# A change to a kernel

A Trainium2 kernel in Tile. Each change is traced through the code before it is run; then its result is given, and at the end why.

## The inputs

From the reference program:

~~~python
D_MODEL = 1024
BATCH = 1
SEQ = 256
DEPTH = 2
CHUNK = 64
N_A = DEPTH // 2
N_B = DEPTH - N_A
D_FF = 2816
GMLP_WIDTH = 4 * D_MODEL
GMLP_HALF = GMLP_WIDTH // 2
GMLP_WINDOW = 128
GMLP_GROUPS = 8
GMLP_GROUP_DIM = GMLP_HALF // GMLP_GROUPS
N_HEADS = 16
HEAD_DIM = D_MODEL // N_HEADS
LEFT_CHUNKS = 8
BAND = (LEFT_CHUNKS + 1) * CHUNK
LEFT_PAD = LEFT_CHUNKS * CHUNK
MAX_REL = 4 * CHUNK
N_REL = (CHUNK - 1) + MAX_REL + 1
ALPHA = (2.0 * DEPTH) ** 0.25
BETA = (8.0 * DEPTH) ** -0.25
LN_EPS = 1e-5
N_MOD = 9
kernel_name = "hybrid_gmlp_yoco_chunk_attention_encoder"
_drawn_inputs = setup_inputs
def setup_inputs(seed: int = 0) -> dict:
    key = jax.random.key(seed)
    ks = jax.random.split(key, 24)
    D = D_MODEL
    f32 = jnp.float32
    nrm = lambda k, shape: jax.random.normal(k, shape, dtype=f32)
    v_scale = jnp.concatenate([jnp.ones((D,), f32), jnp.full((D,), BETA, f32)])
    return {
        "x": nrm(ks[0], (BATCH, SEQ, D)),
        "c": nrm(ks[1], (BATCH, D)),
        "w_ada": nrm(ks[2], (DEPTH, D, N_MOD * D)) * (0.1 * D ** -0.5),
        "b_ada": nrm(ks[3], (DEPTH, N_MOD * D)) * 0.01,
        "ln_g": 1.0 + 0.01 * nrm(ks[4], (DEPTH, 3, D)),
        "ln_b": 0.01 * nrm(ks[5], (DEPTH, 3, D)),
        "ffn_gu": nrm(ks[6], (DEPTH, 2, D, 2 * D_FF)) * D ** -0.5,
        "ffn_down": nrm(ks[7], (DEPTH, 2, D_FF, D)) * (BETA * D_FF ** -0.5),
        "gmlp_w_in": nrm(ks[8], (N_A, D, GMLP_WIDTH)) * D ** -0.5,
        "gmlp_b_in": 0.01 * nrm(ks[9], (N_A, GMLP_WIDTH)),
        "gmlp_ln_g": 1.0 + 0.01 * nrm(ks[10], (N_A, GMLP_HALF)),
        "gmlp_ln_b": 0.01 * nrm(ks[11], (N_A, GMLP_HALF)),
        "gmlp_w_s": nrm(ks[12], (N_A, GMLP_GROUPS, GMLP_WINDOW, GMLP_WINDOW)) * (0.5 * GMLP_WINDOW ** -0.5),
        "gmlp_b_s": 1.0 + 0.01 * nrm(ks[13], (N_A, GMLP_GROUPS, GMLP_WINDOW)),
        "gmlp_w_out": nrm(ks[14], (N_A, GMLP_HALF, D)) * (BETA * GMLP_HALF ** -0.5),
        "w_ada_kv": nrm(ks[15], (D, 2 * D)) * (0.1 * D ** -0.5),
        "b_ada_kv": 0.01 * nrm(ks[16], (2 * D,)),
        "w_kv": nrm(ks[17], (D, 2 * D)) * D ** -0.5 * v_scale[None, :],
        "attn_w_q": nrm(ks[18], (N_B, D, D)) * D ** -0.5,
        "attn_rel_bias": 0.5 * nrm(ks[19], (N_B, N_HEADS, N_REL)),
        "attn_w_o": nrm(ks[20], (N_B, D, D)) * (BETA * D ** -0.5),
    }
def setup_inputs(seed=0):
    import zlib
    import numpy as np
    out = dict(_drawn_inputs(seed))
    spreads = {}
    factors = {'b_ada': 8.0,
     'gmlp_b_in': 8.0,
     'gmlp_ln_g': 64.0,
     'gmlp_ln_b': 64.0,
     'gmlp_b_s': 54.774,
     'w_ada_kv': 5.077,
     'b_ada_kv': 27.216,
     'attn_rel_bias': 4.599}
    for name, (base, spread) in spreads.items():
        noise = np.random.default_rng([zlib.crc32(name.encode()), seed]).standard_normal(out[name].shape)
        drawn = base * np.exp(spread * noise) if base else spread * noise
        out[name] = __import__('jax').numpy.asarray(drawn.astype(out[name].dtype))
    for name, factor in factors.items():
        out[name] = (out[name] * factor).astype(out[name].dtype)
    return out
~~~

## The kernel

This version passes the check below.

~~~python
from contextlib import ExitStack
import concourse.bass as bass
import concourse.tile as tile
from concourse import mybir
from concourse.masks import make_identity
from concourse._compat import with_exitstack
F32 = mybir.dt.float32
F32R = mybir.dt.float32r
AF = mybir.ActivationFunctionType
ALU = mybir.AluOpType
AX = mybir.AxisListType
P = 128
D = 1024
SEQ = 256
NT = SEQ // P
KD = D // P
D_FF = 2816
GH = 2048
NG = 8
NH = 16
HD = 64
CH = 64
NREL = 320
RELW = 384
ALPHA = 4.0 ** 0.25
EPS = 1e-5
NEG = -1.0e30
HALVES = (0, 512, 1024)
ENDS = [HALVES, (0, 512, 768, 1024)]
N_RAW = 6
N_UNIT = 11
N_BIG = 18
LAG_A = 3
LAG_H = (4.5, 5)
LAG_H2 = 2
LAG_R = ((18, 22), (18, 22))
LAG_S = 1
LAG_HL = 2
LAG_K = 8
LAG_W = 8
LAG_T = 1.5
LAG_V = ((5, 8, 28, 32), (5, 9, 30, 36))
AHEAD = 6
AHEAD_H = 8
LAG_G = 8
N_WARM = (6, 28)
COLS = [(0, 1), (0, 0), (0, 4), (0, 3), (0, 7), (0, 6), (1, 1), (1, 0), ("kv", 1), ("kv", 0),
        (1, 4), (1, 3), (1, 7), (1, 6)]
N_MODS = len(COLS)
COLS += [(l, m) for l in range(2) for m in (2, 5, 8)]
SUMS = [(0, 2), (0, 4), (0, 3), (0, 5), (0, 7), (0, 6), (0, 8), (1, 1), (1, 0), ("kv", 1), ("kv", 0),
        (1, 2), (1, 4), (1, 3), (1, 5), (1, 7), (1, 6), (1, 8)]
@with_exitstack
def encoder_kernel(ctx, tc, a, out):
    nc = tc.nc
    ET = mybir.EngineType
    PSUM = bass.MemoryType.PSUM
    pool = lambda name, bufs, **kw: ctx.enter_context(tc.tile_pool(name=name, bufs=bufs, **kw))
    const = pool("const", 1)
    rawp = pool("rawp", N_RAW)
    unitp = pool("unitp", N_UNIT)
    htp = pool("htp", 8)
    bigp = pool("bigp", N_BIG)
    xp = pool("xp", 1)
    rowp = pool("rowp", 1)
    gatep = pool("gatep", 2)
    dramp = pool("dramp", 2, space=bass.MemoryType.DRAM)
    sgp = pool("sgp", 5)
    ap_ = pool("ap", 4)
    bcp = pool("bcp", 2)
    smp = pool("smp", 4)
    modp = pool("modp", 6)
    ps = pool("ps", 6, space=PSUM)
    pt = pool("pt", 2, space=PSUM)
    uid = [0]
    def nm(s):
        uid[0] += 1
        return f"{s}_{uid[0]}"
    c_row = const.tile([P, D], F32, name="c_row")
    c_raw = const.tile([P, KD], F32, name="c_raw")
    nc.sync.dma_start(out=c_raw, in_=a["c"].rearrange("o (p j) -> (o p) j", j=KD))
    X = [xp.tile([P, D], F32, name=f"X{t}") for t in range(NT)]
    c_act = const.tile([P, KD], F32, name="c_act")
    bcol = const.tile([P, len(COLS), KD], F32, name="bcol")
    ident = const.tile([P, P], F32, name="ident")
    make_identity(nc, ident)
    nc.scalar.activation(c_act, c_raw, AF.Silu)
    mhalf = const.tile([P, 1], F32, name="mhalf")
    nc.vector.memset(mhalf, -0.5)
    lncols = const.tile([P, 2, 6, KD], F32, name="lncols")
    bs_sb = const.tile([P, NG], F32, name="bs_sb")
    wsT = const.tile([P, NG, P], F32, name="wsT")
    def load_first():
        nc.sync.dma_start(out=bcol, in_=a["b_cols"])
        for sl in (slice(0, N_MODS, 2), slice(N_MODS, None)):
            nc.gpsimd.tensor_scalar(bcol[:, sl], bcol[:, sl], 1.0, None, op0=ALU.add)
    def load_x(t):
        nc.sync.dma_start(out=X[t], in_=a["x"][t * P:(t + 1) * P, :])
    def load_small():
        nc.sync.dma_start(out=lncols, in_=a["lncols"])
        nc.sync.dma_start(out=bs_sb, in_=a["b_sT"])
        nc.sync.dma_start(out=wsT, in_=a["w_sT"])
        nc.gpsimd.memset(wsT[CH:P, :, 0:CH], 0.0)
    def load_raw(srcs, p=None, tag="raw"):
        raw = (p or rawp).tile([P, D], F32, tag=tag, name=nm("raw"))
        for view, src in srcs(raw):
            nc.sync.dma_start(out=view, in_=src)
        count["loads"] += 1
        return raw
    def load_col(ci, j):
        return load_raw(lambda raw: [(raw, a["w_cols"][ci, j * P:(j + 1) * P, :])])
    def column(ci, j, m, raw):
        nc.vector.tensor_tensor_reduce(out=raw, in0=raw, in1=c_row, scale=1.0,
                                       scalar=bcol[:, ci, j:j + 1], op0=ALU.mult, op1=ALU.add,
                                       accum_out=m[:, j:j + 1])
    mods = {}
    count = {"loads": 0}
    vec = {}
    def sum_step(key, j):
        ci = COLS.index(key)
        if j == 0:
            vec[key] = modp.tile([P, KD], F32, tag="mod", name=nm("mod"))
        column(ci, j, vec[key], load_col(ci, j))
        if j == KD - 1:
            if ci < N_MODS:
                mods[key] = vec[key]
            else:
                finish_gate(key, vec[key])
    gates = []
    def finish_gate(key, m):
        if key[1] != 5:
            nc.vector.tensor_scalar(m, m, 0.5, None, op0=ALU.mult)
        row = dramp.tile([1, D], F32, tag="grow", name=nm("grow"))
        nc.gpsimd.dma_start(out=row.rearrange("o (p j) -> (o p) j", j=KD), in_=m)
        def load():
            g = gatep.tile([P, D], F32, tag="gate", name=nm("gate"))
            nc.sync.dma_start(out=g, in_=row.partition_broadcast(P))
            mods[key] = g
        gates.append((count["loads"] + LAG_G, load))
    def load_gates(all_=False):
        while gates and (all_ or count["loads"] >= gates[0][0]):
            gates.pop(0)[1]()
    sums = [(key, j) for key in SUMS for j in range(KD)]
    ada = {"rate": [(0.0, 0.0)], "credit": 0.0}
    def pump(n, quiet):
        left, rate = ada["rate"][0]
        if not quiet:
            ada["credit"] = min(ada["credit"] + n * rate, 2.0)
        if len(ada["rate"]) > 1:
            ada["rate"][0] = (left - n, rate)
            if left - n <= 0:
                ada["rate"].pop(0)
    def run_sums(full):
        if sums and ada["credit"] >= (2.0 if full else 1.0):
            ada["credit"] -= 1.0
            sum_step(*sums.pop(0))
    def need(*keys):
        while any(k in [k_ for k_, _ in sums] for k in keys):
            sum_step(*sums.pop(0))
    stream = []
    part_ = {}
    ready = {}
    now = {"hi": 0, "lo": 0, "freed": 0, "ahead": 0, "first": 0, "n": 1, "ticks": 1.0, "at": 0.0,
           "next": 0}
    def prep_hi():
        n = now["hi"]
        raw = load_raw(stream[n])
        hi = unitp.tile([P, D], F32R, tag="hi", name=nm("hi"))
        nc.scalar.copy(hi, raw)
        part_[n] = raw, hi
        now["hi"] += 1
    def prep_lo():
        n = now["lo"]
        if n == now["hi"]:
            prep_hi()
        raw, hi = part_.pop(n)
        lo = unitp.tile([P, D], F32R, tag="lo", name=nm("lo"))
        nc.vector.tensor_tensor(lo, raw, hi.bitcast(F32), op=ALU.subtract)
        ready[n] = hi, lo
        now["lo"] += 1
    def prep(to, soon=0):
        free = min(now["freed"] + N_UNIT, len(stream))
        done_ = now["lo"]
        while now["lo"] < min(soon if now["lo"] > done_ else max(int(to), soon), free):
            prep_lo()
        while now["hi"] < min(now["lo"] + 1, free):
            prep_hi()
        return now["lo"] > done_
    def get(n):
        while now["lo"] <= n:
            prep_lo()
        return ready[n]
    def begin(n, ahead=AHEAD):
        now.update(ahead=ahead, first=now["next"], n=n, ticks=NT * n, at=0.0, next=now["next"] + n)
        return range(now["first"], now["next"])
    def row_units(w, k0, nk, c0=0):
        return [lambda raw, k=k: [(raw, w[k * P:(k + 1) * P, c0:c0 + D])]
                for k in range(k0, k0 + nk)]
    def gu_units(w, c0, wd):
        wv = w.rearrange("k (s f) -> k s f", s=2)
        if wd == 512:
            return [lambda raw, k=k: [(raw.rearrange("p (s n) -> p s n", s=2),
                                       wv[k * P:(k + 1) * P, :, c0:c0 + 512])] for k in range(KD)]
        def two(raw, k):
            rv = raw.rearrange("p (q s n) -> p q s n", q=2, s=2)
            return [(rv[:, q], wv[(k + q) * P:(k + q + 1) * P, :, c0:c0 + 256]) for q in range(2)]
        return [lambda raw, k=k: two(raw, k) for k in range(0, KD, 2)]
    def new_accs(nb):
        return [ps.tile([P, 512], F32, tag="ps", name=nm("acc")) for _ in range(nb)]
    def mm_unit(accs, xs, w, ui, nk, k0=0, ns=None, cuts=HALVES):
        wh, wl = w
        nb = len(accs)
        per = 2 if nb == 1 else 1
        for q in range(per):
            k = k0 + ui * per + q
            xh, xl = xs[k]
            cols = [(accs[s][:, :cuts[q + s + 1] - cuts[q + s]], slice(cuts[q + s], cuts[q + s + 1]))
                    for s in (range(nb) if ns is None else ns)]
            for acc, sl in cols:
                nc.tensor.matmul(acc, lhsT=xh, rhs=wh[:, sl], start=k == 0, stop=False)
                nc.tensor.matmul(acc, lhsT=xh, rhs=wl[:, sl], start=False, stop=False)
            for acc, sl in cols:
                nc.tensor.matmul(acc, lhsT=xl, rhs=wh[:, sl], start=False, stop=k == nk - 1)
    late = []
    def after(n, fn, early=False):
        late.append([n, fn, early])
    def flush():
        while late:
            late.pop(0)[1]()
    def tick(n, soon=0, quiet=False, split=True):
        for e in late:
            e[0] -= n
        due = [e for e in late if e[0] <= 0]
        for e in sorted(due, key=lambda e: not e[2]):
            late.remove(e)
            e[1]()
        now["at"] += n
        full = split and prep(now["first"] + now["ahead"] + now["n"] * now["at"] / now["ticks"], soon)
        pump(n, quiet)
        if not quiet:
            run_sums(full)
        load_gates()
    def gemm_pass(t, xs, units, nk, nb=2, accs=None, k0=0, cuts=HALVES, half=None):
        accs = accs or new_accs(nb)
        for ns in ([[s] for s in range(nb)] if half else [None]):
            share = (cuts[ns[0] + 1] - cuts[ns[0]]) / D if ns else 1
            for i, n in enumerate(units):
                mm_unit(accs, xs, get(n), i, nk, k0, ns, cuts)
                if t == NT - 1 and (not ns or ns[0] == nb - 1):
                    now["freed"] = n + 1
                tick(share, n + 3 if t == 0 else 0, half is not None,
                     half is None or t == 0 or (i % 2 == 1 and i < 6))
            if half:
                half(ns[0], accs[ns[0]])
        return accs
    def split4(src, tiles, then, lag=LAG_S):
        hi, lo = tiles
        nc.scalar.copy(hi, src)
        def second():
            nc.vector.tensor_tensor(lo, src, hi.bitcast(F32), op=ALU.subtract)
            then()
        after(lag, second, True)
    def tiles4(hi, lo, n):
        return [(hi[:, q * P:(q + 1) * P], lo[:, q * P:(q + 1) * P]) for q in range(n)]
    def transpose_split(src, n, p, tag, store):
        tp = pt.tile([P, 512], F32, tag="pt", name=nm("tp"))
        for q in range(n):
            nc.tensor.transpose(tp[:, q * P:(q + 1) * P], src[:, q * P:(q + 1) * P], ident)
        hi = p.tile([P, 512], F32R, tag=tag, name=nm("th"))
        lo = p.tile([P, 512], F32R, tag=tag, name=nm("tl"))
        split4(tp[:, :n * P], (hi[:, :n * P], lo[:, :n * P]),
               lambda: store.extend(tiles4(hi, lo, n)))
    def modulated(tp, A, B, js, p, tag, store, lag):
        w = len(js) * P
        hf = sgp.tile([P, 512], F32, tag="sg", name=nm("hf"))
        for i, j in enumerate(js):
            sl = slice(i * P, (i + 1) * P)
            nc.scalar.activation(hf[:, sl], tp[:, sl], AF.Identity,
                                 bias=B[:, j:j + 1], scale=A[:, j:j + 1])
        hi = p.tile([P, 512], F32R, tag=tag, name=nm("hh"))
        lo = p.tile([P, 512], F32R, tag=tag, name=nm("hl"))
        split4(hf[:, :w], (hi[:, :w], lo[:, :w]),
               lambda: store.extend(tiles4(hi, lo, len(js))), lag)
    def make_h(t, half, mods_):
        js = range(half * 4, half * 4 + 4)
        tp = pt.tile([P, 512], F32, tag="pt", name=nm("hp"))
        for i, j in enumerate(js):
            nc.tensor.transpose(tp[:, i * P:(i + 1) * P], X[t][:, j * P:(j + 1) * P], ident)
        (A, B, p, tag, store), *others = mods_
        modulated(tp, A, B, js, p, tag, store[t], LAG_HL)
        if others:
            xs = bigp.tile([P, 512], F32, tag="b", name=nm("xs"))
            nc.scalar.copy(xs, tp)
        for A, B, p, tag, store in others:
            after(LAG_K, lambda A=A, B=B, p=p, tag=tag, store=store:
                  modulated(xs, A, B, js, p, tag, store[t], LAG_S))
    def affine(scl, shift, ln):
        A = modp.tile([P, KD], F32, tag="A", name=nm("A"))
        B = modp.tile([P, KD], F32, tag="B", name=nm("B"))
        g, b = lncols[:, 0, ln, :], lncols[:, 1, ln, :]
        nc.vector.tensor_tensor(A, scl, g, op=ALU.mult)
        nc.vector.tensor_tensor(B, scl, b, op=ALU.mult)
        nc.vector.tensor_tensor(B, B, shift, op=ALU.add)
        return A, B
    def add_y(t, n, acc, gate, first, cuts):
        if gate not in mods:
            need(gate)
            load_gates(True)
        if waiting[t]:
            flush()
        sl = slice(cuts[n], cuts[n + 1])
        w = sl.stop - sl.start
        tmp = sgp.tile([P, w], F32, tag="sg", name=nm("gy"))
        nc.vector.tensor_tensor(tmp, acc[:, :w], mods[gate][:, sl], op=ALU.mult)
        if first:
            nc.vector.scalar_tensor_tensor(X[t][:, sl], X[t][:, sl], ALPHA, tmp,
                                           op0=ALU.mult, op1=ALU.add)
        else:
            nc.vector.tensor_tensor(X[t][:, sl], X[t][:, sl], tmp, op=ALU.add)
    def pieces(x_, cuts):
        return [x_[:, c0:c1] for c0, c1 in zip(cuts, cuts[1:])]
    class Stats:
        def __init__(self, n):
            self.n = 0
            self.st = smp.tile([P, n, 6], F32, tag=f"st{n}", name=nm("st"))
        def add(self, x_):
            nc.vector.bn_stats(out=self.st[:, self.n, :], in_=x_)
            self.n += 1
        def rstd(self):
            mv = smp.tile([P, 2], F32, tag="mv", name=nm("mv"))
            nc.vector.bn_aggr(out=mv, in_=self.st)
            rs = smp.tile([P, 2], F32, tag="rs", name=nm("rs"))
            nc.vector.tensor_scalar(rs[:, 0:1], mv[:, 1:2], EPS, None, op0=ALU.add)
            nc.gpsimd.tensor_tensor(rs[:, 1:2], rs[:, 0:1], mhalf, op=ALU.pow)
            return mv[:, 0:1], rs[:, 1:2]
    lnrow = {}
    def load_lnrow(ln):
        g = rowp.tile([P, D], F32, tag="lng", name=nm("lng"))
        b = rowp.tile([P, D], F32, tag="lnb", name=nm("lnb"))
        nc.sync.dma_start(out=g, in_=a["ln_g"][ln:ln + 1, :].partition_broadcast(P))
        nc.sync.dma_start(out=b, in_=a["ln_b"][ln:ln + 1, :].partition_broadcast(P))
        lnrow[ln] = (g, b)
    waiting = [[], []]
    def residual_affine(t, ln):
        def part(sl):
            g, b = lnrow[ln]
            nc.vector.tensor_tensor(X[t][:, sl], X[t][:, sl], g[:, sl], op=ALU.mult)
            nc.vector.tensor_tensor(X[t][:, sl], X[t][:, sl], b[:, sl], op=ALU.add)
            waiting[t].remove(sl)
        waiting[t] = [slice(i * 512, (i + 1) * 512) for i in range(2)]
        for lag, sl in zip(LAG_R[t], waiting[t]):
            after(lag, lambda sl=sl: part(sl))
    hT = [[], []]
    hkT = [[], []]
    def end_sublayer(t, stats, ln, nxt):
        mu, rs = stats.rstd()
        for x_ in pieces(X[t], HALVES):
            nc.vector.tensor_scalar(x_, x_, mu, rs, op0=ALU.subtract, op1=ALU.mult)
        hT[t] = []
        after(LAG_H[t], lambda: make_h(t, 0, nxt["mods"]))
        def second():
            make_h(t, 1, nxt["mods"])
            residual_affine(t, ln)
            if t == 0:
                after(LAG_W, lambda: load_lnrow(ln))
        after(LAG_H[t] + LAG_H2, second)
    def last_y(t, gate, first, done, cuts=HALVES):
        stats = Stats(len(cuts) - 1)
        def half(n, acc):
            add_y(t, n, acc, gate, first, cuts)
            stats.add(X[t][:, cuts[n]:cuts[n + 1]])
            if n == len(cuts) - 2:
                done(t, stats)
        return half
    def gu_out(t, accs, wd, aT, lag=LAG_A):
        g, u = accs if wd == 512 else (accs[0][:, :wd], accs[0][:, wd:])
        sg = sgp.tile([P, 512], F32, tag="sg", name=nm("sg"))
        nc.scalar.activation(sg[:, :wd], g, AF.Silu)
        def second():
            av = ap_.tile([P, 512], F32, tag="a", name=nm("a"))
            nc.vector.tensor_tensor(av[:, :wd], u, sg[:, :wd], op=ALU.mult)
            after(lag, lambda: transpose_split(av, wd // P, bigp, "b", aT[t]))
        after(LAG_S, second)
    def gu_part(part, aT):
        for c0, wd in part:
            units = begin(KD if wd == 512 else KD // 2)
            for t in range(NT):
                accs = gemm_pass(t, Later(hT, t), units, KD, nb=wd // 256)
                gu_out(t, accs, wd, aT)
    def first_gu_part(w_gu, part, aT):
        units = [gu_units(w_gu, c0, wd) for c0, wd in part]
        warm = pt.tile([P, 512], F32, tag="pt", name=nm("warm"))
        for i in range(N_WARM[0]):
            nc.tensor.transpose(warm[:, i % 4 * P:(i % 4 + 1) * P], ident, ident)
        for n, copy in enumerate((nc.scalar.copy, nc.vector.tensor_copy)):
            warm = pt.tile([P, 512], F32, tag="pt", name=nm("cps"))
            for q in range(4):
                cj = c_act[:, n * 4 + q:n * 4 + q + 1]
                nc.tensor.transpose(warm[:, q * P:(q + 1) * P], cj.to_broadcast([P, P]), ident)
            copy(c_row[:, n * 512:(n + 1) * 512], warm)
        warm = pt.tile([P, 512], F32, tag="pt", name=nm("warm"))
        for i in range(N_WARM[1]):
            nc.tensor.transpose(warm[:, i % 4 * P:(i % 4 + 1) * P], ident, ident)
        accs = [[new_accs(2) for _ in range(NT)], [new_accs(2)]]
        accs[1].append([pt.tile([P, 512], F32, tag="pt", name=nm("acc")) for _ in range(2)])
        sc, sh = (modp.tile([P, KD], F32, tag="mod", name=nm("mod")) for _ in range(2))
        xT = [rowp.tile([P, D], F32, tag=tag, name=nm("xT")) for tag in ("lng", "lnb")]
        cur = {}
        def tiles(k):
            if k % 2 == 0:
                cur["hf"] = sgp.tile([P, 512], F32, tag="sg", name=nm("hf"))
                cur["hi"] = htp.tile([P, 512], F32R, tag="h", name=nm("hh"))
                cur["lo"] = htp.tile([P, 512], F32R, tag="h", name=nm("hl"))
            sl = slice(k % 2 * SEQ, (k % 2 + 1) * SEQ)
            for t in range(NT):
                s_ = slice(sl.start + t * P, sl.start + (t + 1) * P)
                hT[t].append((cur["hi"][:, s_], cur["lo"][:, s_]))
            return cur["hf"][:, sl], (cur["hi"][:, sl], cur["lo"][:, sl])
        def matmuls(gi, k, w):
            wh, wl = w
            pairs = [(hT[t][k], acc, slice(n * 512, (n + 1) * 512))
                     for t in range(NT) for n, acc in enumerate(accs[gi][t])]
            for (xh, _), acc, sl in pairs:
                nc.tensor.matmul(acc, lhsT=xh, rhs=wh[:, sl], start=k == 0, stop=False)
            for (_, xl), acc, sl in pairs:
                nc.tensor.matmul(acc, lhsT=xl, rhs=wh[:, sl], start=False, stop=False)
            for (xh, _), acc, sl in pairs:
                nc.tensor.matmul(acc, lhsT=xh, rhs=wl[:, sl], start=False, stop=k == KD - 1)
        def halves(srcs):
            raw = load_raw(srcs)
            hi = unitp.tile([P, D], F32R, tag="hi", name=nm("hi"))
            lo = unitp.tile([P, D], F32R, tag="lo", name=nm("lo"))
            nc.scalar.copy(hi, raw)
            def second():
                nc.vector.tensor_tensor(lo, raw, hi.bitcast(F32), op=ALU.subtract)
                return hi, lo
            return second
        def load_x(k, n):
            part = slice(k % 4 * SEQ, (k % 4 + n) * SEQ)
            nc.sync.dma_start(out=xT[k // 4][:, part], in_=a["xT"][:, k // 4, part])
        def modulate(k):
            hf, (hi, lo) = tiles(k)
            nc.scalar.activation(hf, xT[k // 4][:, k % 4 * SEQ:(k % 4 + 1) * SEQ], AF.Identity,
                                 bias=sh[:, k:k + 1], scale=sc[:, k:k + 1])
            nc.scalar.copy(hi, hf)
            return hf, lambda: nc.vector.tensor_tensor(lo, hf, hi.bitcast(F32), op=ALU.subtract)
        raws = [load_col(ci, 0) for ci in range(2)]
        load_first()
        load_x(0, 1)
        raw = load_raw(units[0][0], gatep, "gate")
        for ci, m in enumerate((sc, sh)):
            column(ci, 0, m, raws[ci])
        hf, split_h = modulate(0)
        split_h()
        for t in range(NT):
            for n, acc in enumerate(accs[0][t]):
                nc.tensor.matmul(acc, lhsT=hf[:, t * P:(t + 1) * P], rhs=raw[:, n * 512:(n + 1) * 512],
                                 start=True, stop=False)
        second = halves(units[1][0])
        for k in range(1, KD):
            raws = [load_col(ci, k) for ci in range(2)]
            if k == 1 or k % 2 == 0:
                load_x(k, 1 if k == 1 else 2)
            matmuls(1, k - 1, second())
            first = halves(units[0][k])
            for ci, m in enumerate((sc, sh)):
                column(ci, k, m, raws[ci])
            hf, split_h = modulate(k)
            w = first()
            split_h()
            matmuls(0, k, w)
            second = halves(units[1][k])
        w = second()
        prep(1)
        for t in range(NT):
            gu_out(t, accs[0][t], 512, aT, 5 + t)
        matmuls(1, KD - 1, w)
        tick(2, 3)
        for t in range(NT):
            gu_out(t, accs[1][t], 512, aT, 5 + t)
    class Later:
        def __init__(self, store, t):
            self.store, self.t = store, t
        def __getitem__(self, k):
            if k >= len(self.store[self.t]):
                flush()
            return self.store[self.t][k]
    def down_chunks(nk):
        cut = [0, *range(nk % KD or KD, nk + 1, KD)]
        return list(zip(cut, cut[1:]))
    def down(nk, aT, gate, first, done=None, before_last=None, cuts=(HALVES, HALVES)):
        accs = [None] * NT
        for k0, k1 in down_chunks(nk):
            last = k1 == nk
            units = begin(k1 - k0, AHEAD_H if last and done else AHEAD)
            if last and before_last:
                before_last()
            for t in range(NT):
                half = last_y(t, gate, first, done, cuts[t]) if last and done else None
                accs[t] = gemm_pass(t, Later(aT, t), units, nk, len(cuts[t]) - 1, accs[t], k0,
                                    cuts[t], half)
                if last and not done:
                    for n in range(len(cuts[t]) - 1):
                        add_y(t, n, accs[t][n], gate, first, cuts[t])
    def ffn(l, i, gate, done, before_last, parts, start=None, cuts=(HALVES, HALVES)):
        for pi, part in enumerate(parts):
            aT = [[], []]
            if start and pi == 0:
                first_gu_part(a["ffn_gu"][l, i], part[:2], aT)
                start()
                gu_part(part[2:], aT)
            else:
                gu_part(part, aT)
            last = pi == len(parts) - 1
            down(sum(w for _, w in part) // P, aT, gate, pi == 0,
                 done if last else None, before_last if last else None,
                 cuts if last else (HALVES, HALVES))
    def ffn_stream(l, i, parts, skip=0):
        for pi, part in enumerate(parts):
            for c0, wd in part[skip if pi == 0 else 0:]:
                stream.extend(gu_units(a["ffn_gu"][l, i], c0, wd))
            stream.extend(row_units(a["ffn_down"][l, i], part[0][0] // P,
                                    sum(w for _, w in part) // P))
    PARTS1 = [[(c, 512) for c in (0, 512, 1024)], [(1536, 512), (2048, 512), (2560, 256)]]
    PARTS2 = [[(0, 512), (512, 512)], [(1024, 512), (1536, 256)], [(1792, 512), (2304, 512)]]
    def gmlp_stream():
        for c0 in (GH, GH + D):
            stream.extend(row_units(a["w_in"], 0, KD, c0))
        for ui in range(2):
            stream.extend(row_units(a["w_in"], 0, KD, ui * D))
            stream.extend(row_units(a["w_out"], ui * KD, KD))
    def gmlp(gate, done, before_last):
        V = [[bigp.tile([P, 512], F32, tag="b", name=nm("V")) for _ in range(4)] for _ in range(NT)]
        stats = [Stats(4) for _ in range(NT)]
        def bias_tiles(c0):
            bts = []
            for n in range(2):
                bt = bcp.tile([P, 512], F32, tag="bc", name=nm("bin"))
                nc.scalar.dma_start(
                    out=bt, in_=a["b_in"][:, c0 + n * 512:c0 + (n + 1) * 512].partition_broadcast(P))
                bts.append(bt)
            return bts
        vrow = []
        def load_vrow(n):
            gb = []
            for src in ("v_g", "v_b"):
                x_ = bigp.tile([P, 512], F32, tag="b", name=nm(src))
                nc.sync.dma_start(out=x_, in_=a[src][:, n * 512:(n + 1) * 512].partition_broadcast(P))
                gb.append(x_)
            vrow.append(gb)
        def v_norm(t):
            mu, rs = stats[t].rstd()
            def part(n):
                v, (g, b) = V[t][n], vrow[n]
                nc.vector.scalar_tensor_tensor(v, v, mu, g, op0=ALU.subtract, op1=ALU.mult)
                nc.vector.scalar_tensor_tensor(v, v, rs, b, op0=ALU.mult, op1=ALU.add)
            for n in range(4):
                after(LAG_V[t][n], lambda n=n: part(n))
        for vi in range(2):
            units = begin(KD)
            bts = bias_tiles(GH + vi * D)
            if vi == 1:
                for n in range(4):
                    after(4 if n < 2 else 32 + 2 * n, lambda n=n: load_vrow(n))
            for t in range(NT):
                accs = gemm_pass(t, Later(hT, t), units, KD)
                vs = V[t][vi * 2:vi * 2 + 2]
                for n, v in enumerate(vs):
                    nc.vector.tensor_tensor(v, accs[n], bts[n], op=ALU.add)
                    nc.scalar.activation(v, v, AF.Gelu)
                def second(t=t, vs=vs, vi=vi):
                    for v in vs:
                        stats[t].add(v)
                    if vi == 1:
                        v_norm(t)
                after(LAG_S, second)
        def spatial(t, us, ui, aT):
            sps = []
            for n in range(2):
                sp = pt.tile([P, 512], F32, tag="pt", name=nm("sp"))
                for q in range(2):
                    g = ui * 4 + n * 2 + q
                    sl = slice(q * 256, (q + 1) * 256)
                    nc.tensor.matmul(sp[:, sl], lhsT=wsT[:, g, :], rhs=V[t][ui * 2 + n][:, sl],
                                     start=True, stop=True)
                sps.append(sp)
            def second():
                for n, sp in enumerate(sps):
                    av = ap_.tile([P, 512], F32, tag="a", name=nm("us"))
                    for q in range(2):
                        g = ui * 4 + n * 2 + q
                        sl = slice(q * 256, (q + 1) * 256)
                        nc.vector.scalar_tensor_tensor(av[:, sl], sp[:, sl], bs_sb[:, g:g + 1],
                                                       us[n][:, sl], op0=ALU.add, op1=ALU.mult)
                    after(LAG_A - 1 + n,
                          lambda av=av: transpose_split(av, 4, bigp, "b", aT[t]))
            after(LAG_S, second)
        for ui in range(2):
            units = begin(KD)
            bts = bias_tiles(ui * D)
            aT = [[], []]
            for t in range(NT):
                accs = gemm_pass(t, Later(hT, t), units, KD)
                us = []
                for n in range(2):
                    u = sgp.tile([P, 512], F32, tag="sg", name=nm("u"))
                    nc.vector.tensor_tensor(u, accs[n], bts[n], op=ALU.add)
                    nc.scalar.activation(u, u, AF.Gelu)
                    us.append(u)
                after(LAG_S, lambda t=t, us=us, ui=ui, aT=aT: spatial(t, us, ui, aT))
            down(KD, aT, gate, ui == 0, done if ui == 1 else None,
                 before_last if ui == 1 else None)
    def transposed(accs, scale, name, store):
        def turn(n, s_):
            tp = pt.tile([P, 512], F32, tag="pt", name=nm("tp"))
            for q in range(4):
                nc.tensor.transpose(tp[:, q * P:(q + 1) * P], s_[:, q * P:(q + 1) * P], ident)
            store(n, tp)
        for n in range(2):
            s_ = sgp.tile([P, 512], F32, tag="sg", name=nm(name))
            nc.scalar.mul(s_, accs[n], scale)
            after(LAG_T + n, lambda n=n, s_=s_: turn(n, s_))
    def attention_stream():
        for w, c0 in ((a["w_kv"], 0), (a["w_q"], 0), (a["w_kv"], D), (a["w_o"], 0)):
            stream.extend(row_units(w, 0, KD, c0))
    def attention(gate, done, before_last):
        groups = [[tuple(range(b + p, b + 8, 2)) for b in (0, 8) for p in (0, 1)],
                  [tuple(range(b + p, b + 4, 2)) for b in (0, 4, 8, 12) for p in (0, 1)]]
        order = [(t, hs) for t in range(NT) for hs in groups[t]]
        bias = {}
        def load_bias():
            if len(bias) == len(order):
                return
            t, hs = order[len(bias)]
            nk = P * (t + 1)
            bt = bcp.tile([P, len(hs), nk], F32, tag="bc", name=nm("bias"))
            src = bass.AP(a["rel"].tensor, hs[0] * P * RELW + 2 * P - t * P,
                          [[RELW - 1, P], [2 * P * RELW, len(hs)], [1, nk]])
            nc.scalar.dma_start(out=bt, in_=src)
            nc.gpsimd.memset(bt[0:CH, :, nk - CH:nk], NEG)
            bias[t, hs] = bt
        for _ in range(2):
            load_bias()
        kT = [bigp.tile([P, 2, SEQ], F32, tag="b", name=nm("kT")) for _ in range(4)]
        vv = [None] * NT
        qT = [None] * NT
        units = begin(KD)
        for t in range(NT):
            accs = gemm_pass(t, Later(hkT, t), units, KD)
            def store_k(n, tp, t=t):
                for m in range(2):
                    nc.scalar.copy(kT[n * 2 + m][:, :, t * P:(t + 1) * P],
                                   tp.rearrange("p (q s) -> p q s", q=4)[:, m * 2:m * 2 + 2, :])
            transposed(accs, 1.0, "k", store_k)
        units = begin(KD)
        for t in range(NT):
            accs = gemm_pass(t, Later(hT, t), units, KD)
            qT[t] = [bigp.tile([P, 512], F32, tag="b", name=nm("qT")) for _ in range(2)]
            transposed(accs, HD ** -0.5, "q", lambda n, tp, t=t: nc.scalar.copy(qT[t][n], tp))
        st = {}
        oT = [[], []]
        ob = {}
        def scores(t, hs):
            nk = P * (t + 1)
            nh = len(hs)
            bt = bias[t, hs]
            sc = ps.tile([P, 512], F32, tag="ps", name=nm("sc"))
            pr = sgp.tile([P, nh, nk], F32, tag="sg", name=nm("pr"))
            m = smp.tile([P, 4, nh], F32, tag="m", name=nm("m"))
            for q, h in enumerate(hs):
                b0 = (h % 2) * HD
                hp = h // 2
                nc.tensor.matmul(sc[:, q * nk:(q + 1) * nk],
                                 lhsT=qT[t][hp // 4][b0:b0 + HD, (hp % 4) * P:(hp % 4 + 1) * P],
                                 rhs=kT[hp // 2][b0:b0 + HD, hp % 2, 0:nk], start=True, stop=True)
            for q in range(nh):
                nc.vector.tensor_tensor_reduce(out=pr[:, q, :], in0=sc[:, q * nk:(q + 1) * nk],
                                               in1=bt[:, q, :], scale=1.0, scalar=-3.0e38,
                                               op0=ALU.add, op1=ALU.max, accum_out=m[:, 0, q:q + 1])
            nc.vector.tensor_scalar(m[:, 1, :], m[:, 0, :], -1.0, None, op0=ALU.mult)
            for q in range(nh):
                nc.scalar.activation(pr[:, q, :], pr[:, q, :], AF.Exp, bias=m[:, 1, q:q + 1],
                                     scale=1.0, accum_out=m[:, 2, q:q + 1])
            load_bias()
            def second():
                nc.vector.reciprocal(m[:, 3, :], m[:, 2, :])
                for q in range(nh):
                    nc.vector.tensor_scalar(pr[:, q, :], pr[:, q, :], m[:, 3, q:q + 1], None,
                                            op0=ALU.mult)
                st[(t, hs)] = pr
            after(LAG_T, second)
        def probsT(t, hs):
            pr = st[(t, hs)]
            tp = pt.tile([P, 512], F32, tag="pt", name=nm("pT"))
            nb = t + 1
            for q in range(len(hs)):
                for b in range(nb):
                    i = q * nb + b
                    nc.tensor.transpose(tp[:, i * P:(i + 1) * P], pr[:, q, b * P:(b + 1) * P], ident)
            pT = ap_.tile([P, 512], F32, tag="a", name=nm("pTs"))
            nc.scalar.copy(pT, tp)
            st[(t, hs)] = pT
        def v_proj(t, units):
            accs = gemm_pass(t, Later(hkT, t), units, KD)
            vv[t] = []
            for n in range(2):
                v = bigp.tile([P, 512], F32, tag="b", name=nm("vv"))
                nc.scalar.copy(v, accs[n])
                vv[t].append(v)
        def av(t, hs):
            pT = st.pop((t, hs))
            nb = t + 1
            if hs[0] % 8 == 0:
                ob[t] = ps.tile([P, 512], F32, tag="ps", name=nm("ob"))
            o = ob[t]
            for q, h in enumerate(hs):
                r0 = (h % 2) * HD
                c0 = ((h % 8) // 2) * P
                for b in range(nb):
                    i = q * nb + b
                    nc.tensor.matmul(o[r0:r0 + HD, c0:c0 + P],
                                     lhsT=vv[b][h // 8][:, (h % 8) * HD:(h % 8 + 1) * HD],
                                     rhs=pT[:, i * P:(i + 1) * P], start=b == 0, stop=b == nb - 1)
            if hs[-1] % 8 == 7:
                hi = bigp.tile([P, 512], F32R, tag="b", name=nm("oh"))
                lo = bigp.tile([P, 512], F32R, tag="b", name=nm("ol"))
                split4(o, (hi, lo), lambda: oT[t].extend(tiles4(hi, lo, 4)))
        def later(*steps):
            for lag, f, t, gs in steps:
                for g in gs:
                    after(lag, lambda f=f, t=t, g=g: f(t, g))
        units = begin(KD)
        g0, g1 = groups
        later(*((i + 3, scores, 0, g0[i:i + 1]) for i in range(4)))
        v_proj(0, units)
        for i in range(4):
            later((i + 0.5, probsT, 0, g0[i:i + 1]), (i + 0.5, scores, 1, g1[i:i + 1]))
        later((5, av, 0, g0[:2]), (6, av, 0, g0[2:]))
        v_proj(1, units)
        before_last()
        for i in range(4):
            later((0.7 * i, probsT, 1, g1[i:i + 1]), (0.7 * i, scores, 1, g1[i + 4:i + 5]))
        later((3, av, 1, g1[:2]), (4, av, 1, g1[2:4]), (5, probsT, 1, g1[4:6]),
              (6, av, 1, g1[4:6]), (6.5, probsT, 1, g1[6:]), (7, av, 1, g1[6:]))
        units = begin(KD, AHEAD_H)
        for t in range(NT):
            gemm_pass(t, Later(oT, t), units, KD, half=last_y(t, gate, True, done))
    def next_affine(ln, nxt, *keys):
        def f():
            need(*(k for ks in keys for k in ks))
            nxt["mods"] = [affine(mods[s_], mods[b_], ln) + dst
                           for (s_, b_), dst in zip(keys, ((htp, "h", hT), (bigp, "b", hkT)))]
        return f
    def step(ln, *rate):
        ada["rate"] = list(rate)
        nxt = {}
        return lambda t, stats: end_sublayer(t, stats, ln, nxt), nxt
    def final(t, stats):
        mu, rs = stats.rstd()
        g, b = lnrow[5]
        for c0, c1 in zip(ENDS[t], ENDS[t][1:]):
            x_ = X[t][:, c0:c1]
            nc.vector.scalar_tensor_tensor(x_, x_, mu, g[:, c0:c1], op0=ALU.subtract, op1=ALU.mult)
            nc.vector.scalar_tensor_tensor(x_, x_, rs, b[:, c0:c1], op0=ALU.mult, op1=ALU.add)
            nc.sync.dma_start(out=out[t * P:(t + 1) * P, c0:c1], in_=x_)
    def start():
        for lag, fn in ((12, lambda: load_x(0)), (18, lambda: load_x(1)), (40, load_small)):
            after(lag, fn)
    ffn_stream(0, 0, PARTS1, 2)
    gmlp_stream()
    ffn_stream(0, 1, PARTS1)
    ffn_stream(1, 0, PARTS2)
    attention_stream()
    ffn_stream(1, 1, PARTS1)
    with tc.manual_schedule(engines={ET.SP, ET.PE, ET.DVE, ET.Activation, ET.Pool}):
        done, nxt = step(0, (6, 0), (16, 0.55), (96, 0.43), (0, 0))
        ffn(0, 0, (0, 2), done, next_affine(0, nxt, ((0, 4), (0, 3))), PARTS1, start=start)
        done, nxt = step(1, (22, 0), (10, 0.4), (20, 0), (0, 0.28))
        gmlp((0, 5), done, next_affine(1, nxt, ((0, 7), (0, 6))))
        done, nxt = step(2, (18, 0), (0, 0.42))
        ffn(0, 1, (0, 8), done, next_affine(2, nxt, ((1, 1), (1, 0)), (("kv", 1), ("kv", 0))), PARTS1)
        done, nxt = step(3, (22, 0), (0, 0.33))
        ffn(1, 0, (1, 2), done, next_affine(3, nxt, ((1, 4), (1, 3))), PARTS2)
        done, nxt = step(4, (12, 0), (0, 0.47))
        attention((1, 5), done, next_affine(4, nxt, ((1, 7), (1, 6))))
        step(5, (18, 0), (0, 0.3))
        ffn(1, 1, (1, 8), final, lambda: load_lnrow(5), PARTS1, cuts=ENDS)
def kernel(x, c, w_ada, b_ada, ln_g, ln_b, ffn_gu, ffn_down, gmlp_w_in, gmlp_b_in, gmlp_ln_g,
           gmlp_ln_b, gmlp_w_s, gmlp_b_s, gmlp_w_out, w_ada_kv, b_ada_kv, w_kv, attn_w_q,
           attn_rel_bias, attn_w_o):
    import numpy as np
    import concourse.bacc as bacc
    from concourse.bass_utils import run_bass_kernel_spmd
    n = lambda v: np.asarray(v)
    cols = lambda v: n(v).reshape(6, KD, P).transpose(2, 0, 1)
    rel = np.zeros((NH, P, RELW), np.float32)
    rel[:, :, :NREL] = n(attn_rel_bias)[0][:, None, ::-1]
    w_of = lambda l, m: (n(w_ada_kv) if l == "kv" else n(w_ada)[l])[:, m * D:(m + 1) * D]
    b_of = lambda l, m: (n(b_ada_kv).reshape(-1) if l == "kv" else n(b_ada)[l])[m * D:(m + 1) * D]
    feat = lambda i: np.arange(D) if i < N_MODS else np.arange(D).reshape(P, KD).T.reshape(-1)
    by_p = np.arange(D).reshape(P, KD).T.reshape(-1)
    arrays = {
        "x": n(x)[0], "c": n(c).reshape(1, D),
        "xT": n(x)[0].T.reshape(2, KD // 2, P, SEQ).transpose(2, 0, 1, 3).reshape(P, 2, D),
        "w_cols": np.stack([w_of(*k)[by_p].T[feat(i)] for i, k in enumerate(COLS)]),
        "b_cols": np.stack([b_of(*k)[feat(i)].reshape(KD, P) for i, k in enumerate(COLS)])
                  .transpose(2, 0, 1),
        "ln_g": n(ln_g).reshape(6, D), "ln_b": n(ln_b).reshape(6, D),
        "lncols": np.stack([cols(ln_g), cols(ln_b)], axis=1),
        "ffn_gu": n(ffn_gu), "ffn_down": n(ffn_down),
        "w_in": n(gmlp_w_in)[0], "b_in": n(gmlp_b_in), "v_g": n(gmlp_ln_g), "v_b": n(gmlp_ln_b),
        "w_sT": n(gmlp_w_s)[0].transpose(2, 0, 1), "b_sT": n(gmlp_b_s)[0].T,
        "w_out": n(gmlp_w_out)[0],
        "w_kv": n(w_kv), "w_q": n(attn_w_q)[0], "rel": rel, "w_o": n(attn_w_o)[0],
    }
    arrays = {k: np.ascontiguousarray(v) for k, v in arrays.items()}
    nc = bacc.Bacc("TRN2", target_bir_lowering=False, num_devices=1, dynamic_dma_scratch_size=1024)
    aps = {k: nc.dram_tensor(k, v.shape, mybir.dt.from_np(v.dtype), kind="ExternalInput").ap()
           for k, v in arrays.items()}
    out = nc.dram_tensor("out", (SEQ, D), F32, kind="ExternalOutput").ap()
    with tile.TileContext(nc) as tc:
        encoder_kernel(tc, aps, out)
    r = run_bass_kernel_spmd(nc, [arrays], core_ids=[0])
    return r.results[0]["out"].reshape(1, SEQ, D)
~~~

## The check

Each version is built for the chip and then run in the instruction-level simulator with its race detector on. The run must end, and the outputs must be finite and agree with the reference within bounds. A version can fail by a data race, a semaphore race, a deadlock, NaN or inf, wrong values, a read of memory that it has not written, or a refusal by the build. The simulator fills memory that was never written with NaN and refuses most reads of bytes that still belong to an earlier tile. Tile gives a tile its slot at its first write; tiles of one tag take their slots in the order in which the code first writes them, while other ready work may be reordered; a deadlock over slots is found when the kernel is built.

## Change 1, to the kernel above

~~~diff
--- before.py
+++ after.py
@@ -96,8 +96,9 @@
             nc.gpsimd.tensor_scalar(bcol[:, sl], bcol[:, sl], 1.0, None, op0=ALU.add)
     def load_x(t):
         nc.sync.dma_start(out=X[t], in_=a["x"][t * P:(t + 1) * P, :])
+    def load_lncols():
+        nc.sync.dma_start(out=lncols, in_=a["lncols"])
     def load_small():
-        nc.sync.dma_start(out=lncols, in_=a["lncols"])
         nc.sync.dma_start(out=bs_sb, in_=a["b_sT"])
         nc.sync.dma_start(out=wsT, in_=a["w_sT"])
         nc.gpsimd.memset(wsT[CH:P, :, 0:CH], 0.0)
@@ -652,11 +653,6 @@
                     nc.scalar.copy(kT[n * 2 + m][:, :, t * P:(t + 1) * P],
                                    tp.rearrange("p (q s) -> p q s", q=4)[:, m * 2:m * 2 + 2, :])
             transposed(accs, 1.0, "k", store_k)
-        units = begin(KD)
-        for t in range(NT):
-            accs = gemm_pass(t, Later(hT, t), units, KD)
-            qT[t] = [bigp.tile([P, 512], F32, tag="b", name=nm("qT")) for _ in range(2)]
-            transposed(accs, HD ** -0.5, "q", lambda n, tp, t=t: nc.scalar.copy(qT[t][n], tp))
         st = {}
         oT = [[], []]
         ob = {}
@@ -729,19 +725,28 @@
             for lag, f, t, gs in steps:
                 for g in gs:
                     after(lag, lambda f=f, t=t, g=g: f(t, g))
+        g0, g1 = groups
+        def each(f, t, gs, *lags):
+            later(*((lag, f, t, [g]) for lag, g in zip(lags, gs)))
         units = begin(KD)
-        g0, g1 = groups
-        later(*((i + 3, scores, 0, g0[i:i + 1]) for i in range(4)))
+        for t in range(NT):
+            if t == 1:
+                each(scores, 0, g0, 4, 5.5, 7)
+            accs = gemm_pass(t, Later(hT, t), units, KD)
+            qT[t] = [bigp.tile([P, 512], F32, tag="b", name=nm("qT")) for _ in range(2)]
+            transposed(accs, HD ** -0.5, "q", lambda n, tp, t=t: nc.scalar.copy(qT[t][n], tp))
+        units = begin(KD)
+        each(probsT, 0, g0, 1, 2.5, 3.5, 5)
+        each(scores, 0, g0[3:], 1.7)
+        each(scores, 1, g1, 4, 5, 6, 7)
         v_proj(0, units)
-        for i in range(4):
-            later((i + 0.5, probsT, 0, g0[i:i + 1]), (i + 0.5, scores, 1, g1[i:i + 1]))
-        later((5, av, 0, g0[:2]), (6, av, 0, g0[2:]))
+        each(av, 0, g0, 1, 1, 2, 2)
+        each(probsT, 1, g1, 2.5, 3.5, 5, 6.5)
+        each(scores, 1, g1[4:], 3, 4.5, 6, 7.5)
         v_proj(1, units)
         before_last()
-        for i in range(4):
-            later((0.7 * i, probsT, 1, g1[i:i + 1]), (0.7 * i, scores, 1, g1[i + 4:i + 5]))
-        later((3, av, 1, g1[:2]), (4, av, 1, g1[2:4]), (5, probsT, 1, g1[4:6]),
-              (6, av, 1, g1[4:6]), (6.5, probsT, 1, g1[6:]), (7, av, 1, g1[6:]))
+        each(av, 1, g1, 1, 1, 2, 2, 4, 4, 6, 6)
+        each(probsT, 1, g1[4:], 2.5, 3, 4.5, 5)
         units = begin(KD, AHEAD_H)
         for t in range(NT):
             gemm_pass(t, Later(oT, t), units, KD, half=last_y(t, gate, True, done))
@@ -764,7 +769,7 @@
             nc.vector.scalar_tensor_tensor(x_, x_, rs, b[:, c0:c1], op0=ALU.mult, op1=ALU.add)
             nc.sync.dma_start(out=out[t * P:(t + 1) * P, c0:c1], in_=x_)
     def start():
-        for lag, fn in ((12, lambda: load_x(0)), (18, lambda: load_x(1)), (40, load_small)):
+        for lag, fn in ((12, lambda: load_x(0)), (18, lambda: load_x(1)), (40, load_lncols), (150, load_small)):
             after(lag, fn)
     ffn_stream(0, 0, PARTS1, 2)
     gmlp_stream()
~~~

### Trace

1. The diff, hunk by hunk.
   - `load_small` loses the `lncols` DMA, which moves to a new `load_lncols`. It keeps the DMAs of `bs_sb` and `wsT` and the memset of `wsT[CH:P, :, 0:CH]`; all of these tiles are in SBUF pool `const`.
   - The q projection block is removed from before `st`, `oT`, `ob`.
   - It comes back after the helper definitions, with `each(...)` giving new lags to `scores`, `probsT` and `av`. Tags touched: `b`, `sg`, `a`, `m`, `bc`, and the PSUM tags `ps` and `pt`.
   - `start()` queues `load_lncols` at lag 40 and `load_small` at lag 150.

2. `load_lncols`. Is `lncols` written before `affine` reads it? Count T in ticks from `start()`, which runs after `first_gu_part`.
   - Part 1 has one remaining gu group, (1024, 512): 8 units for each of 2 tiles, so T reaches 16.
   - `down(12)` gives chunks (0,4) and (4,12): 8 + 16 = 24 ticks, T = 40.
   - Part 2: 16 + 16, and 4 x 2 for width 256, so T = 80.
   - `down(10)` gives chunks (0,2) and (2,10). The first takes 4 ticks, T = 84, and `before_last` then calls `affine`.
   
   The DMA is emitted at T = 40, ahead of 84. This move closes.

3. `load_small` at 150. Who reads `wsT` and `bs_sb` first? Only `spatial` does: `lhsT=wsT[:, g, :]`, and its `second` reads `bs_sb[:, g:g + 1]`. Continue the count.
   - The last chunk of `down(10)` uses halves. `share` is 0.5, two halves of 8 units make 8 ticks per tile, 16 in all. T = 100 at the start of `gmlp`.
   - `for vi in range(2)`: 16 ticks each, T = 116 and then 132.
   - `for ui in range(2)`, ui = 0, t = 0: 8 ticks, T = 140. Then `after(LAG_S, lambda ... spatial(...))` with `LAG_S = 1`.
   - The first unit of t = 1 ticks to T = 141, and `spatial(0)` runs.
   
   At T = 141 the `load_small` entry, queued with 150 at T = 0, still holds 9. It becomes due at T = 150. The pass of t = 1 ends at T = 148, and `spatial(1)` runs at T = 149, also ahead of it.

4. Could `flush()` have emptied `late` earlier and so run `load_small` in time? There are two callers: `Later.__getitem__`, when k is past the stored length, and `add_y`, when `waiting[t]` is not empty.
   - `add_y` in the first ffn: `waiting = [[], []]`, since `residual_affine` has not run yet at those calls. `end_sublayer(0)` at T = 92 sets `waiting[0]` only through `after(6.5)`, at T = 98.5. The later `add_y` calls in this sublayer are for t = 1, and `waiting[1]` is still empty. No flush.
   - `Later(aT, t)`, part 1. The first group's transposes come at T = 5 and 6, its lows at 6 and 7. The second group's lows come at 7 and 8. The third group ends at 8 and 16, and its lows come at 13 and 21. The down chunk needing k = 8..11 starts at T = 24. No flush.
   - `Later(aT, t)`, part 2. The width-256 group ends at T = 76 and 80, lows at 81 and 85. Tile 0 reads k = 8 after T = 84 and tile 1 after T = 92. No flush.
   - `Later(hT, 0)` in `gmlp`. `make_h` half 0 runs at 96.5 and its low at 98.5. Half 1 runs at 98.5; its low is due at 100.5 and fires at tick 101. k = 0 is read at T = 100, k = 4 at 104. No flush.
   - `Later(hT, 1)`. `end_sublayer(1)` is at T = 100. Half 0 runs at 105, low at 107; half 1 at 107, low at 109. The reads are k = 0 at 108 and k = 4 at 112. No flush.
   - Passes vi = 1 and ui = 0 index a full `hT`. `get`, `prep`, `run_sums` and `load_gates` never call `flush`.
   
   So nothing brings the load forward.

5. What does the early read meet? The `spatial(0)` matmuls of T = 141 are traced on PE while no instruction has yet written `wsT`: neither its DMA nor the memset of its lower corner. Dependencies are recorded from earlier accesses, so no wait on a later DMA can be attached to these matmuls; the later DMA instead becomes a write after the read. The operand is memory that was never written. `bs_sb` follows one tick later at T = 142, also before its DMA. This does not depend on the schedule: the Python order itself places the reads first.

6. Is the old lag consistent with this count? With 40 the DMAs were emitted at T = 40, about 100 ticks ahead of T = 141. Only the new value crosses the reader.

7. Attention, q pass of t = 1. `turn` for tile 0 is due at 1.5 and 2.5 and fires at ticks 2 and 3, writing `qT[0][0]` and `qT[0][1]`. `scores` on `g0` runs at 4, 6 and 7, after both. The `kT` stores of t = 1 were queued before the q pass and are done by its tick 3. Closed.

8. First v pass. The third `scores` ran at tick 7 of the pass before, so its `second` is due at 8.5, tick 1 here. `probsT` fires at ticks 1, 3, 4 and 5. Group 3 has `scores` at tick 2, `second` at 4 and `probsT` at 5. `qT[1]` is written by tick 3 and `scores(1, ...)` starts at 4. `st` holds each key when it is read.

9. Second v pass and output pass. `av(0, ...)` at ticks 1 and 2 needs `vv[0]`, set when `v_proj(0)` returned. `g1[4:]` scores run at 3, 5, 6 and 8; their last `second` falls at 1.5 of the output pass, while the last `probsT` is at 5. `av(1, ...)` runs after `v_proj(1)`, and the final pair at 6 follows `probsT` at 5. The order of `load_bias` matches the order of `scores`. No fault shows in this part.

10. Weighing. The attention reordering appears sound in its data order. The certain fault is `(150, load_small)`: `spatial` reads `wsT` at T = 141 and `bs_sb` at T = 142, and both are first written at T = 150. The forecast is a read of memory never written, on every schedule, in the first spatial matmuls of the gMLP. NaN would only be its consequence.

Verdict before the run: it reads memory that it has not written, or goes out of bounds (chance of passing: 4 in 100).

### Result

The version read memory that it had not written, or went out of bounds.

~~~text
RuntimeError: Attempt to read data for sbuf tensor wsT_119 (id: 16) accessed memory that's uninitialized
~~~

## Trying a fix

Steps 3 and 5 already found this fault. The message's `wsT_119` is the `wsT` tile that `load_small` fills at T = 150, after `spatial` reads it at T = 141. A repair must emit that load before T = 141; its lag is the faulty value.

~~~diff
--- before.py
+++ after.py
@@ -770,5 +770,5 @@
             nc.sync.dma_start(out=out[t * P:(t + 1) * P, c0:c1], in_=x_)
     def start():
-        for lag, fn in ((12, lambda: load_x(0)), (18, lambda: load_x(1)), (40, load_lncols), (150, load_small)):
+        for lag, fn in ((12, lambda: load_x(0)), (18, lambda: load_x(1)), (40, load_lncols), (120, load_small)):
             after(lag, fn)
     ffn_stream(0, 0, PARTS1, 2)
~~~

At lag 120 the DMAs and the `wsT` memset are written 21 ticks before the reads at 141 and 142, so dependencies are recorded; `load_small` still follows `load_lncols`. No tile is added. The attention reorder has not run yet: tag `b` peaks at 18 of 18, `sg` at 5 of 5, `a` at 4 of 4, each with releases written before the next need. The remaining risk is a small one. Chance of passing: 92 in 100.

The patched version passed the check.

The run confirms that lag 120 puts the load ahead of its reader in the simulator; the patched version was not run on a chip. This cures the fault by a tracked write. It gives up 30 ticks of the delay and no part of the attention reorder. No other place shows the slip. "tag `b` peaks at 18 of 18" is false: in the reordered attention it holds at most 14.

## Why change 1 failed

The check requires for most reads, the matmuls' read of `wsT` here among them, that what is read be written before, and outside loops Tile by itself makes a read wait for a write only if that write is already emitted. Before the change, lag 40 put the loads of `wsT` and `bs_sb` ahead of their reads.

A chip would meet the fault too. By the code, the matmuls would multiply by whatever the SBUF held, and the error would go through `aT` into the output. No chip run is shown.

The trace in hindsight. The forecast was right. Step 3 decided it by setting the reader's tick against the load's, and step 4 ruled out an early `flush()`. The stop at the first of the two tiles in step 5 leaves `bs_sb` unreported. The patched version passed with the attention reordering and `(40, load_lncols)` unchanged, which bears out steps 2 and 7 to 9 for the simulator.

To carry over. When a load is emitted from a delayed callback and its lag changes, count the ticks to the point where the first reader is emitted, and allow for any `flush()` that could run the load or the reader early. The load must be emitted first.
